# A change to a kernel

A Trainium2 kernel in raw Bass. Each change is traced through the code before it is run; then its result is given, and at the end why.

## The inputs

From the reference program:

~~~python
D_MODEL = 1024
BATCH = 1
SEQ = 128
DEPTH = 2
DEC_BATCH = 1
DEC_SEQ = 512
PAST_LEN = 128
GRID_W = 64
POOL_WINDOWS = (2, 4, 8, 16)
POOL_GROUPS = 4
POOL_GC = 128
POOL_WIDTH = POOL_GROUPS * POOL_GC
NA_HEADS = 8
NA_HEAD_DIM = 64
NA_WIDTH = NA_HEADS * NA_HEAD_DIM
NA_WIN_ROWS = 8
NA_WIN_COLS = 16
MLA_HEADS = 8
MLA_NOPE_DIM = 64
MLA_ROPE_DIM = 32
MLA_V_DIM = 64
MLA_QK_DIM = MLA_NOPE_DIM + MLA_ROPE_DIM
MLA_Q_LORA = 384
MLA_KV_LORA = 256
MLA_WIDTH = MLA_HEADS * MLA_V_DIM
N_BRANCHES = 3
BRANCH_WIDTH = 512
IN_SPLIT_SIZES = (POOL_WIDTH, NA_WIDTH, NA_WIDTH, NA_WIDTH, MLA_Q_LORA, MLA_KV_LORA, MLA_ROPE_DIM, N_BRANCHES * D_MODEL)
IN_COLS = POOL_WIDTH + 3 * NA_WIDTH + MLA_Q_LORA + MLA_KV_LORA + MLA_ROPE_DIM + N_BRANCHES * D_MODEL
N_GROUPS = 4
EXPERTS_PER_GROUP = 4
N_EXPERTS = N_GROUPS * EXPERTS_PER_GROUP
TOP_K = 2
EXPERT_FF = 256
ROPE_BASE = 10000.0
EPS = 1e-6
Q_BLOCK = 128
NEG_INF = -1e30
kernel_name = 'hybrid_diffusion_prefix_step'
~~~

The reference program's inputs, by name, type and shape:

~~~text
x_prompt: float32 [1, 128, 1024]
x_sample: float32 [1, 512, 1024]
cache_na_k: float32 [1, 2, 128, 8, 64]
cache_na_v: float32 [1, 2, 128, 8, 64]
cache_mla_ckv: float32 [1, 2, 128, 256]
cache_mla_kpe: float32 [1, 2, 128, 32]
c: float32 [1, 1024]
c_ctx: float32 [1024]
w_mod: float32 [2, 1024, 6144]
b_mod: float32 [2, 6144]
g_pre_mix: float32 [2, 1024]
g_post_mix: float32 [2, 1024]
g_pre_ffn: float32 [2, 1024]
g_post_ffn: float32 [2, 1024]
w_in: float32 [2, 1024, 5792]
w_pool: float32 [2, 4, 128, 128]
pool_scale: float32 [2, 512]
na_rpb: float32 [2, 8, 15, 31]
mla_q_norm: float32 [2, 384]
mla_w_uq: float32 [2, 384, 768]
mla_kv_norm: float32 [2, 256]
mla_w_ukv: float32 [2, 256, 1024]
w_branch: float32 [2, 3, 512, 1024]
w_out: float32 [2, 1024, 1024]
w_group_router: float32 [2, 1024, 4]
w_expert_router: float32 [2, 1024, 16]
w_exp_gate: float32 [2, 16, 1024, 256]
w_exp_up: float32 [2, 16, 1024, 256]
w_exp_down: float32 [2, 16, 256, 1024]
~~~

## The kernel

This version passes the check below. Parts that the changes do not touch are left out, as marked.

~~~python
import concourse.bass as bass
from concourse import mybir
from contextlib import ExitStack
F32 = mybir.dt.float32
F32R = mybir.dt.float32r
U32 = mybir.dt.uint32
ALU = mybir.AluOpType
ACT = mybir.ActivationFunctionType
AX_X = mybir.AxisListType.X
ds = bass.ds
P = 128
D = 1024
KD = D // P
N_CTX, N_LAT = 128, 512
T = N_CTX + N_LAT
TT = T // P
N_CACHE = 128
KEYS = T + N_CACHE
KT = KEYS // P
DEPTH = 2
# ... lines 21 to 31 left out
LOW = QL + KVL + RD
MOD = 6 * D
NMOD = MOD // 512
MT, MW = 2, 256
# ... lines 36 to 43 left out
PADT = 8 + N_CTX + 16 + N_LAT + 8
# ... lines 45 to 51 left out
NPAIR = 3
NUNIT = 6
UNIT = 2048
# ... lines 55 to 61 left out
GROUPS = [(c, n) for c in range(2) for n in BRANCHES]
MERGE = [(m, n) for c, n in GROUPS for m in range(4 * c, 4 * c + 4)]
LAST = MERGE[-1]
# ... lines 65 to 68 left out
N_NA, N_ML, N_IN = 2, 4, 6
# ... lines 70 to 130 left out
    for key, u, n, release in chunks:
# ... lines 132 to 139 left out
def bass_hybrid_step(nc, x0, k_cache_t, v_cache, ckv_cache_t, kpe_cache_t, c_t, mod_aux, w_mod, w_in, w_pool,
# ... lines 141 to 144 left out
    PAIR_OF = {key: i % NPAIR for i, key in enumerate(jobs)}
    USE_OF = {key: i // NPAIR + 1 for i, key in enumerate(jobs)}
    UNIT_OF, FILL_OF, RELEASED = plan_ring(chunks)
    with ExitStack() as ctx:
        sems = []
        def sem(name):
            s = ctx.enter_context(nc.semaphore(name))
            sems.append(s)
            return s
        def sb(name, shape, dt=F32):
            return ctx.enter_context(nc.sbuf_tensor(name, shape, dt))
# ... lines 156 to 159 left out
        ring, ring_r = twins("ring", NUNIT * UNIT)
        hT, hT_r = twins("hT", KD * T)
        ysT, ysT_r = twins("ysT", 2 * NM * T)
# ... lines 163 to 167 left out
        r1, r1_r = twins("r1", R1_W)
        PART = KD * 256
        mid, mid_r = twins("mid", 4 * PART)
        LOW_W = QT * T + KVT * KEYS
        assert LOW_W + KEYS + 2 * LOW + 4 * T <= 4 * PART
        u_sb, u_sb_r = twins("u_sb", NM * PADT)
        extra = sb("extra", [P, 2 * MW])
# ... lines 175 to 180 left out
        def view(buf, at, n, **kw):
            v = buf[:, at:at + n]
            if kw:
                (name, size), = kw.items()
                v = v.rearrange(f"p ({name} z) -> p {name} z", **{name: size})
            return v
        low_t = view(mid, 0, LOW_W)
        kpeT = view(mid, LOW_W, KEYS)
        low_tm = view(mid, LOW_W + KEYS, 2 * LOW)
        pp = view(mid, LOW_W + KEYS + 2 * LOW, 4 * T)
# ... lines 191 to 215 left out
        probs = [view(pp, 0, T), view(pp, T, T), view(low_tm, 0, T)]
        probT = [view(pp, 2 * T, T), view(pp, 3 * T, T), view(low_tm, T, T)]
        assert 2 * T <= 2 * LOW
        na_probs = [view(mid, LOW_W + KEYS + i * 2 * NA_KEYS, 2 * NA_KEYS) for i in range(3)]
        na_probT = [view(mid, LOW_W + KEYS + (3 + i) * 2 * NA_KEYS, 2 * NA_KEYS) for i in range(2)]
        assert 10 * NA_KEYS <= 2 * LOW + 4 * T
        c_probs, c_probT = view(pp, 0, NH * P, h=NH), view(pp, 2 * T, NH * P, h=NH)
        yT = [None, view(ysT, 0, NM * T, m=NM), view(ysT, NM * T, NM * T, m=NM)]
        u_pad = view(u_sb, 0, NM * PADT, m=NM)
        sum_a = view(ysT, NM * T, PADT)
        sum_b = view(ysT, NM * T + PADT, PADT)
        mergedT = view(r1, 0, KD * T, k=KD)
        yT[0] = view(r1, 2 * KD * T, NM * T, m=NM)
        y_low = [view(r1_r, 2 * KD * T, NM * T, m=NM), view(ysT_r, 0, NM * T, m=NM), view(ysT_r, NM * T, NM * T, m=NM)]
        y_high = [view(u_sb_r, 0, NM * T, m=NM), view(r1_r, KD * T, NM * T, m=NM), view(r1_r, (KD + NM) * T, NM * T, m=NM)]
        sig = view(r1, (2 * KD + NM) * T, 2 * T, a=2)
        assert (2 * KD + NM + 2) * T <= KEPT
# ... lines 233 to 249 stand in the diff
        pro_aux = view(ysT, 0, 4 * 2 * MW, a=4)
        pro_st = view(mid, 0, 4 * MW, a=4)
        xg = view(r1, 0, 2 * D, a=2)
        xgT = view(r1, 2 * D, 2 * D, a=2)
        yo = view(r1, 10 * D, 2 * D, a=2)
        sil = view(r1, 12 * D, 2 * FF, a=2)
        hid = view(r1, 12 * D + 2 * FF, 2 * FF, a=2)
        gb2 = view(hT, 0, 2 * D, a=2)
        picks = [view(ysT, 2 * t * D, 2 * D, a=2) if t < 2 else view(r1, (0, 2, 10)[t - 2] * D, 2 * D, a=2) for t in range(TT)]
        assert 10 * D >= 2 * KD * T and 12 * D + 4 * FF <= R1_W
# ... lines 260 to 277 left out
        ss, ssx, rs, rstd = sm(8), sm(8), sm(8), sm(8)
# ... lines 279 to 311 left out
        pair = [ctx.enter_context(nc.psum_tensor(f"pair{i}", [P, 1024], F32)) for i in range(NPAIR)]
# ... lines 313 to 318 left out
        mod_rows = nc.dram_tensor("mod_rows", [2, MOD], F32).ap()
        h2_rows = nc.dram_tensor("h2_rows", [T, D], F32).ap()
        expert_out = nc.dram_tensor("expert_out", [NB * BLOCK, D], F32).ap()
        consts_in, x_loaded, x_stored, cv_in, cv_ready = (
            ctx.enter_context(nc.semaphore(n)) for n in ("consts_in", "x_loaded", "x_stored", "cv_in", "cv_ready"))
        pro_in = [ctx.enter_context(nc.semaphore(f"pro_in{i}")) for i in range(4)]
        pro_aux_in, pro_filled, pro_step, pro_rows, pro_stored, pro_bc_in, x_squared = (
            ctx.enter_context(nc.semaphore(n)) for n in ("pro_aux_in", "pro_filled", "pro_step", "pro_rows", "pro_stored", "pro_bc_in", "x_squared"))
# ... lines 327 to 329 left out
        filled = [sem(f"filled{i}") for i in range(NPAIR)]
        freed = [sem(f"freed{i}") for i in range(NPAIR)]
        landed = [sem(f"landed{i}") for i in range(NUNIT)]
        aux_in = [sem(f"aux_in{i}") for i in range(2)]
        mod_row, bc_in = sem("mod_row"), sem("bc_in")
        mod_stored = [sem(f"mod_stored{i}") for i in range(2)]
        bias_in, bias_masked, caches_in, small_in, kpe_in = (sem(n) for n in ("bias_in", "bias_masked", "caches_in", "small_in", "kpe_in"))
        pooled, pool_step, kpe_copied = (sem(n) for n in ("pooled", "pool_step", "kpe_copied"))
        dve_step, act_step = sem("dve_step"), sem("act_step")
        ms_ready, root_ready = sem("ms_ready"), sem("root_ready")
        h_ready = sem("h_ready")
        high_ready, parts_ready, h_high_ready, h_parts_ready, g_high_ready, g_parts_ready = (
            sem(n) for n in ("high_ready", "parts_ready", "h_high_ready", "h_parts_ready", "g_high_ready", "g_parts_ready"))
        low_sq, low_ms, low_root, low_scaled = sem("low_sq"), sem("low_ms"), sem("low_root"), sem("low_scaled")
        caches_out, kpe_out = sem("caches_out"), sem("kpe_out")
        q_ready = sem("q_ready")
        c_shifted, c_exped, c_scaled = sem("c_shifted"), sem("c_exped"), sem("c_scaled")
# ... lines 347 to 352 stand in the diff
            sem(n) for n in ("routed_a", "routed_b", "chosen", "slots_ready", "marks_ready", "blocks_ready"))
        id_ready, ran_on = sem("id_ready"), sem("ran_on")
        xg_in = [sem(f"xg_in{i}") for i in range(2)]
        picked = [sem(f"picked{i}") for i in range(TT)]
        up_in = [sem(f"up_in{i}") for i in range(2)]
        down_in = [sem(f"down_in{i}") for i in range(2)]
        t_filled, t_freed, h_filled, sil_ready, hid_ready, y_filled, y_read = (
            sem(n) for n in ("t_filled", "t_freed", "h_filled", "sil_ready", "hid_ready", "y_filled", "y_read"))
        yo_stored = [sem(f"yo_stored{i}") for i in range(2)]
        rows_zeroed = sem("rows_zeroed")
        gated, normed, added = sem("gated"), sem("normed"), sem("added")
        mixed, sq3, ms3, root3 = (sem(n) for n in ("mixed", "sq3", "ms3", "root3"))
        assert [s.num for s in sems] == list(range(sems[0].num, sems[-1].num + 1))
        def pair_for(eng, key):
            if USE_OF[key] > 1:
                eng.wait_ge(freed[PAIR_OF[key]], USE_OF[key] - 1)
            return pair[PAIR_OF[key]]
        def await_job(eng, key):
            eng.wait_ge(filled[PAIR_OF[key]], USE_OF[key])
            return pair[PAIR_OF[key]]
        def await_read(eng, key):
            eng.wait_ge(freed[PAIR_OF[key]], USE_OF[key])
        def await_summed(eng, i):
            m, n = MERGE[i]
            done = sum(b == n for _, b in MERGE[:i + 1])
            if n == BRANCHES[0]:
                await_read(eng, ("branch", m, n))
            else:
                eng.wait_ge(merged if n == BRANCHES[-1] else summed, done)
        def await_landed(eng, key):
            eng.wait_ge(landed[UNIT_OF[key]], 16 * FILL_OF[key])
        def ring_view(buf, key, k, n):
            return view(buf, UNIT_OF[key] * UNIT, k * n, k=k)
        def half_source(eng, i):
            key, a, _ = HALVES[i]
            await_landed(eng, key)
            if i >= N_WIN:
                return ring_view(ring, key, KD, 256)
            return ring_view(ring, key, KD, 512)[:, :, a * 256:(a + 1) * 256]
        def half_parts(i):
            if i >= N_WIN:
                return gate_high[i % 2], ring_view(ring_r, HALVES[i][0], KD, 256)
            return w_high[i % 2], w_low[i % 2]
# ... lines 396 to 401 stand in the diff
            return v.rearrange("p (c r) -> p c r", r=ROWS)
        def columns_of(v):
            return v.rearrange("p (r c) -> p c r", r=ROWS)
        def grid_rows(buf, t):
            lat = buf[:, 1:TT, :].rearrange("p t n -> p (t n)").rearrange("p (t k c r) -> p r k t c", t=TT - 1, k=KD, r=ROWS)
# ... lines 407 to 412 left out
        def _(sp):
# ... lines 414 to 423 left out
            sp.dma_start(x_res, x0).then_inc(x_stored, 16)
# ... lines 425 to 428 left out
            def load_rows(signal):
                for g in range(2):
                    for i, c0 in enumerate((D, 0)):
                        sp.dma_start(bc1[g][:, i, :], mod_rows[g:g + 1, c0:c0 + D].partition_broadcast(P)).then_inc(signal, 16)
            sp.wait_ge(pro_stored, 16 * MT)
            load_rows(pro_bc_in)
            with sp.Fori(0, DEPTH) as L:
                def src(key):
# ... lines 437 to 448 left out
                    if kind == "ukv":
                        return w_ukv[ds(L, 1)].rearrange("a (k p) n -> p (a k) n", p=P)
                    if kind == "uq":
                        return w_uq[ds(L, 1)].rearrange("a (k p) n -> p (a k) n", p=P)
                    if kind == "gate":
                        c0 = G_AT + key[2] * D + key[1] * 512 + key[3] * 256
                        return wl[:, :, c0:c0 + 256]
                    if kind == "branch":
                        w = w_branch[ds(L, 1)].rearrange("a n (k p) d -> p (a n k) d", p=P)
                        return w[:, 4 * key[2]:4 * key[2] + 4, key[1] * 512:(key[1] + 1) * 512]
                    w = w_out[ds(L, 1)].rearrange("a (k p) n -> p (a k) n", p=P)
                    return w[:, :, key[1] * 256:(key[1] + 1) * 256]
                def zero_spare_blocks():
                    spare_blocks = expert_out.rearrange("(b p) d -> b p d", p=P)
                    n_zeroed = (NB - spare) - L * (NB - spare - 1)
                    with sp.Fori(0, n_zeroed) as b:
# ... lines 465 to 470 stand in the diff
                        n = stored[0]
                        j = MODS[n][0]
                        sp.wait_ge(mod_row, MT * (n + 1))
                        for i in range(MT):
                            at_ = j * 512 + i * MW
                            sp.dma_start(mod_rows[:, at_:at_ + MW], modst[n][32 * i:32 * i + 2]).then_inc(mod_stored[n % 2], 16)
                        stored[0] += 1
                for key, _, _, _ in chunks:
                    for before, release in RELEASED[key]:
# ... lines 480 to 483 left out
                        if before[0] == "mod":
                            store_mods(before[1])
                    s = src(key)
                    k, n = s.shape[1], s.shape[2]
# ... lines 488 to 493 stand in the diff
                        if mod_before(n) is not None:
                            store_mods(mod_before(n))
                        if n == 0:
                            await_job(sp, ("u", NM - 1))
                        if n == N_NA:
                            sp.wait_ge(o_freed, NM)
                        if n == N_IN:
                            store_mods(n - 1)
                            await_mod_stored(sp, n - 1)
                            await_job(sp, ("gate", *LAST))
                        for i in range(MT):
                            sp.dma_start(aux[n][32 * i:32 * i + 2].rearrange("r (a n) -> r a n", a=2),
                                         mod_aux[ds((L + ahead) % DEPTH, 1)][:, j:j + 1].rearrange("a b r (s i n) -> i (a b r) s n", s=2, i=MT)[i])\
# ... lines 507 to 510 left out
                with sp.Fori(0, n_pairs) as it:
                    for s in range(2):
# ... lines 513 to 516 left out
                        for w, at_ in ((w_gate, 0), (w_up, 2048)):
                            sp.dma_start(w13[s][:, at_:at_ + 2048].rearrange("p (k f) -> p k f", k=KD),
                                         w[ds(L * NE + e, 1)].rearrange("a (k p) f -> p (a k) f", p=P)).then_inc(up_in[s], 16)
                        sp.wait_ge(y_filled, it * 2 + (s + 1))
                        sp.dma_start(w2s[s].rearrange("p (k f) -> p k f", k=FT),
                                     w_down[ds(L * NE + e, 1)].rearrange("a (k p) f -> p (a k) f", p=P)).then_inc(down_in[s], 16)
                store_mods(NMOD - 1)
                for n in (NMOD - 2, NMOD - 1):
                    await_mod_stored(sp, n)
                sp.wait_ge(picked[TT - 1], 32)
                load_rows(bc_in)
                for t in range(TT):
                    if t < TT - 1:
                        sp.wait_ge(added, t + 1)
                    else:
                        sp.wait_ge(x2_new, TT + 1)
                    sp.dma_start(x_res[t * P:(t + 1) * P, :], x2[:, t, :]).then_inc(x_stored, 16)
# ... lines 534 to 539 left out
            sp.wait_ge(x_stored, 16 + DEPTH * 16 * TT)
        @block.scalar
        def _(act):
# ... lines 543 to 556 left out
            with act.Fori(0, DEPTH) as L:
# ... lines 558 to 571 left out
                def split_high(i):
# ... lines 573 to 575 left out
                    nc.scalar.copy(half_parts(i)[0], w).then_inc(high_ready, 1)
                def branch_high(g):
                    key = ("branch", *GROUPS[g])
                    await_landed(act, key)
                    if g:
                        c, n = GROUPS[g - 1]
                        await_job(act, ("gate", 4 * c + 3, n))
                    nc.scalar.copy(branch_parts(g)[0], ring_view(ring, key, NM, 512)).then_inc(b_high_ready, 1)
                def branch_input_high(n):
                    for m in range(NM):
                        nc.scalar.copy(y_high[n][:, m, :], yT[n][:, m, :]).then_inc(y_high_ready, 1)
# ... lines 587 to 600 left out
                act.wait_ge(x_stored, L * (16 * TT) + 16)
# ... lines 602 to 604 left out
                for m in range(NM):
                    ps = await_job(act, ("nk", m))
                    nc.scalar.copy(nkT[:, m, 0:3 * P], ps[:, TMID:TMID + 3 * P])
                    nc.scalar.copy(nkT[:, m, 4 * P:6 * P], ps[:, TMID + 3 * P:TMID + T]).then_inc(freed[PAIR_OF[("nk", m)]], 1)
# ... lines 609 to 633 left out
                for t in range(TT):
                    ps = await_job(act, ("low", t))
                    nc.scalar.activation(pp[:, 0:QL], ps[:, LMID:LMID + QL], ACT.Square,
                                         accum_out=ss2[:, 2 * t:2 * t + 1])
                    nc.scalar.activation(pp[:, QL:QL + KVL], ps[:, LMID + QL:LMID + QL + KVL], ACT.Square,
                                         accum_out=ss2[:, 2 * t + 1:2 * t + 2]).then_inc(low_sq, 1)
# ... lines 640 to 643 left out
                    nc.scalar.copy(ltm[:, t % 2, :], ps[:, LMID:LMID + LOW]).then_inc(freed[PAIR_OF[("low", t)]], 1)
                    if t == 0:
                        await_read(act, ("low", 0))
# ... lines 647 to 651 left out
                def attend_context(kind, n, scale):
# ... lines 653 to 655 left out
                    nc.scalar.copy(c_probT, ps[:, :].rearrange("p (h c) -> p h c", h=NH)).then_inc(freed[PAIR_OF[(kind + "c", 1)]], 1)
                na_units, ml_units = attention_steps("na"), attention_steps("ml")
                NU = len(na_units)
                def neighbourhood():
                    for i in range(NU + LAG_PV):
                        j = i - LAG_PT
                        if 0 <= j < NU:
# ... lines 663 to 668 left out
                            nc.scalar.copy(na_probT[j % 2][:, 0:w], ps[:, 0:w]).then_inc(freed[PAIR_OF[("nat", j)]], 1)
                        if i < NU:
                            w = na_width(na_units[i][1])
                            for a in range(2):
# ... lines 673 to 677 left out
                                ins = nc.scalar.activation(own, own, ACT.Exp, scale=-1.0, bias=na_negm[i % 3][:, a:a + 1],
                                                           accum_out=na_rsum[i % 3][:, a:a + 1])
                            ins.then_inc(exped, 1)
                def latent():
                    for i in range(len(ml_units) + LAG_PV):
                        j = i - LAG_PT
                        if 0 <= j < len(ml_units):
# ... lines 685 to 689 left out
                            nc.scalar.copy(probT[j % 3], ps[:, 0:T]).then_inc(freed[PAIR_OF[("mlt", j)]], 1)
                        if i < len(ml_units):
                            await_read(act, ("mls", i))
                            nc.scalar.activation(probs[i % 3], probs[i % 3], ACT.Exp, scale=-1.0,
                                                 bias=negms[i % 3], accum_out=rsums[i % 3]).then_inc(exped, 1)
                        if i % 3 == 1 and i // 3 < KD:
                            k = i // 3
                            nc.scalar.copy(g_high[k], h_t[:, k, :]).then_inc(g_high_ready, 1)
# ... lines 698 to 700 left out
                for t in range(KT):
                    ps = await_job(act, ("vm", t))
                    nc.scalar.copy(vm[:, t, :], ps[:, 0:512]).then_inc(freed[PAIR_OF[("vm", t)]], 1)
                await_mod_stored(act, 1)
                for m in range(NM):
                    ps = await_job(act, ("kn", m))
                    nc.scalar.copy(kT[0:HD, 2 * m, :], ps[0:HD, KMID:KMID + KEYS])
                    nc.scalar.copy(kT[0:HD, 2 * m + 1, :], ps[HD:P, KMID:KMID + KEYS]).then_inc(freed[PAIR_OF[("kn", m)]], 1)
                attend_context("ml", 2, QKD ** -0.5)
                latent()
                act.wait_ge(pv_done, NU + len(ml_units) // 2)
                split_high(N_WIN)
                act.wait_ge(o_freed, NM)
# ... lines 714 to 719 stand in the diff
                        await_summed(act, i - 2)
                    nc.scalar.activation(sig[:, i % 2, :], ps[:, MID:MID + T], ACT.Sigmoid)\
                        .then_inc(freed[PAIR_OF[("gate", m, n)]], 1)
                    if i % 2 and N_WIN + 2 + i // 2 < len(HALVES):
                        split_high(N_WIN + 2 + i // 2)
# ... lines 725 to 727 left out
                    if i % 4 == 2 and i // 4 + 1 < len(GROUPS):
                        branch_high(i // 4 + 1)
                    if i == POOL_AT:
                        for g in range(NM):
                            ps = await_job(act, ("pool", g))
# ... lines 733 to 753 stand in the diff
                    nc.scalar.copy(h2T[:, t % 2, :], ps[:, :]).then_inc(freed[PAIR_OF[("ht", t)]], 1)
                def root(t, count):
                    act.wait_ge(ms3, count)
# ... lines 757 to 769 stand in the diff
                    if t:
                        tail_transposed(t - 1)
                tail_transposed(TT - 1)
                await_mod_stored(act, N_IN)
                await_mod_stored(act, N_IN + 1)
                for g in range(2):
                    act.dma_start(gb2[:, g, :], mod_rows[g:g + 1, 5 * D:6 * D].partition_broadcast(P)).then_inc(gb_in, 16)
# ... lines 777 to 788 left out
                with act.Fori(0, n_pairs) as it:
                    for s in range(2):
                        act.wait_ge(h_filled, it * 2 + (s + 3))
                        nc.scalar.activation(sil[:, s, :], pair[1][:, s * 512:s * 512 + FF], ACT.Silu).then_inc(sil_ready, 1)
                        act.wait_ge(y_filled, it * 2 + (s + 3))
                        act.wait_ge(yo_stored[s], it * 16 + 16)
                        nc.scalar.copy(yo[:, s, :], (pair[2], opair)[s][:, :]).then_inc(y_read, 1)
# ... lines 796 to 801 left out
                for t in range(TT):
# ... lines 803 to 805 left out
                    nc.scalar.activation((hT, ysT)[t % 2][:, 4 * D:5 * D], picks[t][:, 0, :], ACT.Square,
                                         accum_out=ss[:, t:t + 1]).then_inc(sq3, 1)
# ... lines 808 to 813 left out
                act.wait_ge(x2_new, TT + 1)
                await_mod_stored(act, NMOD - 1)
                token_squares(TT - 1)
                act.wait_ge(root3, 3 * TT)
                act.wait_ge(x_squared, L * TT + 2 * TT)
# ... lines 819 to 822 left out
        def _(dve):
# ... lines 824 to 826 left out
            for i in range(4):
                dve.wait_ge(pro_filled, i + 1)
                for j in range(MT):
                    own = slice(32 * j, 32 * j + 2)
                    V.scalar_tensor_tensor(out=pro_st[own, i, :], in0=pair[i // 2][own, (i % 2) * 512:(i % 2) * 512 + MW],
                                           scalar=float(i // 2), in1=pro_aux[own, i, 0:MW],
                                           op0=ALU.add, op1=ALU.add).then_inc(pro_step, 1)
                dve.wait_ge(pro_step, MT * (i + 1))
                for j in range(MT):
                    own = slice(32 * j, 32 * j + 2)
                    V.tensor_tensor(pro_st[own, i, :], pro_st[own, i, :], pro_aux[own, i, MW:2 * MW], ALU.mult).then_inc(pro_rows, 1)
            dve.wait_ge(x_squared, TT)
            dve.wait_ge(pro_bc_in, 64)
            with dve.Fori(0, DEPTH) as L:
                steps = [0]
                def link(ins):
                    ins.then_inc(dve_step, 1)
                    steps[0] += 1
                    dve.wait_ge(dve_step, steps[0])
                def mod_rows_of(n):
                    ps = await_job(dve, ("mod", n))
                    dve.wait_ge(aux_in[n % 2], 16 * MT * (n // 2 + 1))
                    if mod_before(n) is not None:
                        await_mod_stored(dve, mod_before(n))
# ... lines 851 to 857 left out
                    for i in range(MT):
                        own = slice(32 * i, 32 * i + 2)
                        V.tensor_tensor(modst[n][own], modst[n][own], aux[n][own, MW:2 * MW], ALU.mult).then_inc(mod_row, 1)
                def split_low(i):
                    dve.wait_ge(high_ready, i + 1)
                    w = half_source(dve, i)
                    high, low = half_parts(i)
                    V.tensor_tensor(low, w, high, ALU.subtract).then_inc(parts_ready, 1)
                def branch_low(g):
                    dve.wait_ge(b_high_ready, g + 1)
                    key = ("branch", *GROUPS[g])
                    await_landed(dve, key)
                    high, low = branch_parts(g)
                    V.tensor_tensor(low, ring_view(ring, key, NM, 512), high, ALU.subtract).then_inc(b_parts_ready, 1)
# ... lines 872 to 876 left out
                V.tensor_scalar(rs[:, 0:TT], ssx[:, 0:TT], 1.0 / D, EPS, ALU.mult, ALU.add).then_inc(ms_ready, 1)
                dve.wait_ge(root_ready, 1)
                link(V.reciprocal(rstd[:, 0:TT], rs[:, 0:TT]))
                for t in range(TT):
# ... lines 881 to 885 left out
                    V.tensor_tensor(hb[:, t % 2, :], hb[:, t % 2, :], rows[:, 1, :], ALU.add).then_inc(h_ready, 1)
                dve.wait_ge(x_stored, L * (16 * TT) + 16)
# ... lines 888 to 924 left out
                for t in range(TT):
                    dve.wait_ge(low_sq, t + 1)
                    V.tensor_scalar(rs2[:, 2 * t:2 * t + 1], ss2[:, 2 * t:2 * t + 1], 1.0 / QL, EPS, ALU.mult, ALU.add)
                    V.tensor_scalar(rs2[:, 2 * t + 1:2 * t + 2], ss2[:, 2 * t + 1:2 * t + 2], 1.0 / KVL, EPS,
                                    ALU.mult, ALU.add).then_inc(low_ms, 1)
                    dve.wait_ge(low_root, t + 1)
                    link(V.reciprocal(rstd2[:, 2 * t:2 * t + 2], rs2[:, 2 * t:2 * t + 2]))
                    await_read(dve, ("low", t))
# ... lines 933 to 936 left out
                    if t:
# ... lines 938 to 944 left out
                        last = V.tensor_tensor(kp, kp, rot, ALU.add)
# ... lines 946 to 953 left out
                def attend_context(kind, n, n_mod):
                    ps = await_job(dve, (kind + "c", 0))[:, :].rearrange("p (h c) -> p h c", h=NH)
                    link(V.reduce_max(c_max, ps, AX_X))
                    V.tensor_tensor(c_probs, ps, by_head(c_max), ALU.subtract).then_inc(freed[PAIR_OF[(kind + "c", 0)]], 1)
# ... lines 958 to 971 left out
                def neighbourhood(n_mod):
# ... lines 973 to 992 left out
                    for i in range(NU + LAG_PV):
# ... lines 994 to 1001 left out
                        if done >= 0 and na_units[done][1] == TT - 2:
                            m = na_units[done][0]
                            at_ = m % 2 * 512
# ... lines 1005 to 1010 left out
                def latent(n_mod):
                    def maxima(i):
# ... lines 1013 to 1015 left out
                        V.tensor_scalar(probs[i % 3], ps[:, MID:MID + T], -QKD ** -0.5, MOST, ALU.mult, ALU.min,
                                        accum_out=negms[i % 3]).then_inc(freed[PAIR_OF[("mls", i)]], 1)
# ... lines 1018 to 1022 left out
                    for i in range(len(ml_units) + LAG_PV):
# ... lines 1024 to 1032 left out
                        if i % 3 == 2 and i // 3 < KD:
                            k = i // 3
                            dve.wait_ge(g_high_ready, k + 1)
                            V.tensor_tensor(g_low[:, k, :], h_t[:, k, :], g_high[k], ALU.subtract).then_inc(g_parts_ready, 1)
# ... lines 1037 to 1044 left out
                for h in range(NH):
# ... lines 1046 to 1053 left out
                    V.tensor_tensor(qT[HD:QKD, h, N_CTX:T], qT[HD:QKD, h, N_CTX:T], swapped[HD:QKD], ALU.add)\
                        .then_inc(q_ready, 1)
                    dve.wait_ge(q_ready, h + 1)
                attend_context("ml", 2, N_NA)
                latent(N_NA + 1)
                split_low(N_WIN)
                mod_rows_of(N_ML + 1)
                await_mod_stored(dve, N_IN - 1)
# ... lines 1062 to 1068 stand in the diff
                    ins = V.tensor_tensor(mergedT[:, m, :] if first else sig[:, i % 2, :], ps[:, MID:MID + T], sig[:, i % 2, :], ALU.mult)
                    ins.then_inc(freed[PAIR_OF[("branch", m, n)]], 1)
                    if not first:
                        await_read(dve, ("branch", m, n))
                        ins = V.tensor_tensor(mergedT[:, m, :], mergedT[:, m, :], sig[:, i % 2, :], ALU.add)
                        ins.then_inc(merged if n == BRANCHES[-1] else summed, 1)
                    if i % 2 and N_WIN + 2 + i // 2 < len(HALVES):
                        split_low(N_WIN + 2 + i // 2)
                    if i == 0:
                        branch_input_low(2)
                    if i % 4 == 2 and i // 4 + 1 < len(GROUPS):
# ... lines 1080 to 1085 stand in the diff
                    dve.wait_ge(root3, count)
                    link(V.reciprocal(rstd[:, t:t + 1], rs[:, t:t + 1]))
                def logits(t):
                    ps = await_job(dve, ("lg", t))
                    V.tensor_copy(lg[:, t, :], ps[:, 0:LG]).then_inc(freed[PAIR_OF[("lg", t)]], 1)
                dve.wait_ge(gb_in, 32)
                dve.wait_ge(x2_in, 16)
# ... lines 1093 to 1109 stand in the diff
                logits(TT - 2)
                mod_rows_of(N_IN + 1)
                logits(TT - 1)
                await_read(dve, ("lg", TT - 1))
                def wide(v, n=EG):
# ... lines 1115 to 1123 left out
                V.tensor_tensor(e4, lgg, wide(gmax), ALU.subtract).then_inc(routed_a, 1)
# ... lines 1125 to 1135 left out
                V.tensor_tensor(m2, m2, m1, ALU.subtract).then_inc(routed_a, 1)
# ... lines 1137 to 1140 left out
                V.tensor_tensor(chs, ch1, ch2, ALU.add).then_inc(chosen, 1)
# ... lines 1142 to 1163 left out
                for t in range(TT):
                    last = V.scalar_tensor_tensor(out=slots[:, t, :], in0=blk_start, scalar=float(BLOCK),
# ... lines 1166 to 1201 left out
                def transposed(b, s):
                    dve.wait_ge(t_filled, b + 3)
                    V.tensor_copy(xgT[:, s, :], pair[0][:, :]).then_inc(t_freed, 1)
# ... lines 1205 to 1219 left out
                dve.wait_ge(gb_in, 64)
# ... lines 1221 to 1227 left out
                for t in range(TT):
# ... lines 1229 to 1235 left out
                    V.tensor_tensor(x2[:, t, :], x2[:, t, :], a, ALU.add).then_inc(added if t < TT - 1 else x2_new, 1)
                dve.wait_ge(x2_new, TT + 1)
# ... lines 1238 to 1241 left out
        def _(pool):
# ... lines 1243 to 1245 left out
            with pool.Fori(0, DEPTH) as L:
                steps = [0]
                def link(ins):
                    ins.then_inc(pool_step, 1)
                    steps[0] += 1
                    pool.wait_ge(pool_step, steps[0])
                for t in range(TT - 2):
                    if t == 1:
                        pool.wait_ge(x_stored, L * (16 * TT) + 16)
# ... lines 1255 to 1274 left out
                for g, w in enumerate(POOL_W):
                    u = u_pad[:, g, :]
                    link(G.tensor_tensor(sum_a[:, 1:PADT], u[:, 0:PADT - 1], u[:, 1:PADT], ALU.add))
                    cur, nxt, lo, hi = sum_a, sum_b, 1, PADT
                    for d in (1, 2, 4)[:g]:
                        link(G.tensor_tensor(nxt[:, lo + d:hi - d], cur[:, lo:hi - 2 * d], cur[:, lo + 2 * d:hi], ALU.add))
# ... lines 1281 to 1286 left out
                    G.tensor_tensor(u[:, C_AT:L_AT + N_LAT], nxt[:, C_AT:L_AT + N_LAT], u[:, C_AT:L_AT + N_LAT],
                                    ALU.subtract).then_inc(pooled, 1)
                    pool.wait_ge(pooled, g + 1)
                await_job(pool, ("vm", 0))
                await_read(pool, ("lowt", TT - 1))
                pool.wait_ge(caches_in, 80)
                await_mod_stored(pool, 1)
                for h in range(NH):
                    G.tensor_copy(kT[HD:QKD, h, :], kpeT[HD:QKD, :]).then_inc(kpe_copied, 1)
                await_read(pool, ("list", 0))
                pool.wait_ge(h2_stored, 16 * TT)
                pool.wait_ge(blocks_ready, 1)
                n_pairs = pool.value_load(pair_count[0:1], min_val=1, max_val=NB // 2)
                with pool.Fori(0, n_pairs) as it:
                    for s in range(2):
                        pool.wait_ge(t_filled, it * 2 + (s + 1))
                        pool.sem_inc(ran_on, 1)
                        G.tensor_copy(src_id[s], src_ids[:, ds(it * 2 + s, 1)]).then_inc(id_ready, 1)
                        pool.wait_ge(id_ready, it * 2 + (s + 1))
                        pool.sem_inc(ran_on, 1)
                        pool.indirect_dma_start(xg[:, s, :], None, h2_rows,
# ... lines 1308 to 1324 left out
        def _(pe):
# ... lines 1326 to 1336 left out
            with pe.Fori(0, DEPTH) as L:
                def chunk(key, k, n):
                    await_landed(pe, key)
                    return ring_view(ring, key, k, n)
                def mm(out, lhsT, rhs, first, last):
                    return nc.tensor.matmul(out, lhsT, rhs, start=first, stop=last, skip_group_check=True)
# ... lines 1343 to 1350 left out
                def three_products(out, w_parts, x_parts, first, last):
                    for j, (a, b) in enumerate(((0, 0), (0, 1), (1, 0))):
                        ins = mm(out, w_parts[a], x_parts[b], first and j == 0, last and j == 2)
                    return ins
# ... lines 1355 to 1372 left out
                def turned(key, pieces):
                    ps = pair_for(pe, key)
                    for s, a in pieces:
                        last = nc.tensor.transpose(ps[0:s.shape[1], a:a + P], s, ident)
                    last.then_inc(filled[PAIR_OF[key]], 1)
# ... lines 1378 to 1437 left out
                def neighbourhood(n_mod):
                    heads = [slice(a * HD, (a + 1) * HD) for a in range(2)]
                    def scores(i):
# ... lines 1441 to 1443 left out
                        if t < TT - 2:
                            first, step = ((1, 1), (2, 2), (4, 1))[t]
                            at_ = (t + 1) * P
# ... lines 1447 to 1449 left out
                        else:
                            at_ = T - P
# ... lines 1452 to 1462 left out
                    def values(i):
# ... lines 1464 to 1467 left out
                        w, at_, pT = na_width(t), m % 2 * 512 + t * P, na_probT[i % 2]
# ... lines 1469 to 1547 left out
                def branch_split(m, n, g):
# ... lines 1549 to 1554 left out
                    last.then_inc(filled[PAIR_OF[("branch", m, n)]], 1)
                def pool_products():
                    pe.wait_ge(small_in, 80)
                    pe.wait_ge(pooled, NM)
                    for g in range(NM):
                        ps = pair_for(pe, ("pool", g))
                        wg = wpool_sb[:, g * P:(g + 1) * P]
                        mm(ps[:, 1024 - T:512], wg, u_pad[:, g, C_AT:C_AT + N_CTX], True, True)
                        mm(ps[:, 512:1024], wg, u_pad[:, g, L_AT:L_AT + N_LAT], True, True)\
                            .then_inc(filled[PAIR_OF[("pool", g)]], 1)
                pe.wait_ge(g_parts_ready, KD)
                for i, (m, n) in enumerate(MERGE):
                    c, g = m // 4, i // 4
                    channels_split(("gate", m, n), HALF_OF[(("gate", c, n, m % 4 // 2), m % 4 // 2)], m % 2 * P, by_channel)
                    if i % 4 == 0:
                        pe.wait_ge(b_parts_ready, g + 1)
                        pe.wait_ge(y_parts_ready, (BRANCHES.index(n) + 1) * NM)
# ... lines 1572 to 1588 stand in the diff
                    for k in range(KD):
                        last = mm(ps[:, 0:LG], h2T[:, t % 2, k * P:(k + 1) * P], router_sb[:, k * LG:(k + 1) * LG],
                                  k == 0, k == KD - 1)
                    last.then_inc(filled[PAIR_OF[("lg", t)]], 1)
                def count_chosen(_):
# ... lines 1594 to 1596 left out
                    mm(ps[:, 0:TT * NE], tri, cf, True, True)
                    mm(ps[:, 128:128 + TT * NE], ones, cf, True, True).then_inc(filled[PAIR_OF[("cnt", 0)]], 1)
                def list_tokens(_):
                    pe.wait_ge(marks_ready, 1)
                    ps = pair_for(pe, ("list", 0))
                    for i in range(2 * TT):
                        last = mm(ps[:, 0:NB], at_place[:, i, :], in_block[:, i, :], i == 0, i == 2 * TT - 1)
                    last.then_inc(filled[PAIR_OF[("list", 0)]], 1)
                steps_of = {"list": list_tokens, "y": out_tile, "ht": tail_turn, "lg": tail_logits, "mod": modulate, "cnt": count_chosen}
# ... lines 1606 to 1658 left out
def kernel(**inputs):
# ... lines 1660 to 1674 left out
    aux = np.stack([a["b_mod"].reshape(DEPTH, NMOD, 512), gains.reshape(DEPTH, NMOD, 512)], 2).reshape(DEPTH, NMOD, 1, 1024)
# ... lines 1676 to 1737 left out
~~~

## The check

Each version is built for the chip and then run in the instruction-level simulator with its race detector on. The run must end, and the outputs must be finite and agree with the reference within bounds. A version can fail by a data race, a semaphore race, a deadlock, NaN or inf, wrong values, a read of memory that it has not written, or a refusal by the build. The simulator fills memory that was never written with NaN and refuses most reads of bytes that still belong to an earlier tile.

## Change 1, to the kernel above

~~~diff
--- before.py
+++ after.py
@@ -233,17 +233,20 @@
         x2 = view(r1, KD * T, TT * D, t=TT)
         gb1 = view(u_sb, 0, 2 * D, a=2)
         bc2 = view(r1, 10 * D, 4 * D, a=4)
-        yb = view(pp, 0, 2 * D, a=2)
-        h2 = view(ysT, 0, TT * D, t=TT)
-        h2T = view(low_t, 0, 2 * D, a=2)
+        yb = view(hT, 4 * D, D)
+        h2 = view(mid, 2 * D, 2 * D, a=2)
+        h2T = view(mid, 0, 2 * D, a=2)
+        merged_high, merged_low = view(ysT_r, 0, KD * T, k=KD), view(r1_r, 0, KD * T, k=KD)
+        out_high = [view(mid_r, 2 * PART, 2 * PART), view(hT_r, 0, 2 * PART)]
+        assert 2 * PART <= 4 * D and 4 * D <= 2 * PART
         squares = view(r1, 14 * D, D)
         tail = (2 * KD + NM + 4) * T
         st_ml = view(r1, KEPT + 2 * T, MW)
         assert NH * T + NH * KEYS + KT * 512 <= KEPT and tail + 512 <= R1_W
         aux_na, aux_ml = view(ysT, NM * T + 2 * PADT, 2 * MW), view(extra, 0, 2 * MW)
         st_in = view(r1, NQ_W + T_W, MW)
-        aux = [aux_na] * N_NA + [aux_ml] * (N_IN - N_NA) + [view(low_tm, 0, 2 * MW), view(low_t, 2 * D, 2 * MW)] * 3
-        modst = [st_in] * N_NA + [st_ml] * (N_IN - N_NA) + [view(r1, tail, MW), view(pp, 2 * D, MW)] * 3
+        aux = [aux_na] * N_NA + [aux_ml] * (N_IN - N_NA) + [view(extra, 0, 2 * MW), view(u_sb, 2 * D, 2 * MW)] * 3
+        modst = [st_in] * N_NA + [st_ml] * (N_IN - N_NA) + [view(r1, tail, MW), view(r1, tail + MW, MW)] * 3
         w13 = [view(ring, (1 - s) * 6144, 4096) for s in range(2)]
         w2s = [view(ring, (1 - s) * 6144 + 4096, 2048) for s in range(2)]
         pro_w = [view(ring, i * SLOT, SLOT, k=KD) for i in range(3)] + [view(hT, 0, SLOT, k=KD)]
@@ -347,6 +350,8 @@
         biased, exped, scaled, pv_done, o_freed = (sem(n) for n in ("biased", "exped", "scaled", "pv_done", "o_freed"))
         y_high_ready, y_parts_ready, b_high_ready, b_parts_ready, summed = (
             sem(n) for n in ("y_high_ready", "y_parts_ready", "b_high_ready", "b_parts_ready", "summed"))
+        merged_high_ready, merged_parts_ready, out_high_ready, out_parts_ready = (
+            sem(n) for n in ("merged_high_ready", "merged_parts_ready", "out_high_ready", "out_parts_ready"))
         merged, x2_in, gb_in, bc2_in = sem("merged"), sem("x2_in"), sem("gb_in"), sem("bc2_in")
         x2_new, h2_ready, h2_stored = sem("x2_new"), sem("h2_ready"), sem("h2_stored")
         routed_a, routed_b, chosen, slots_ready, marks_ready, blocks_ready = (
@@ -396,6 +401,8 @@
         def branch_parts(g):
             key = ("branch", *GROUPS[g])
             return view(ring_r, (UNIT_OF[key] + 1) * UNIT, UNIT, k=NM), ring_view(ring_r, key, NM, 512)
+        def out_parts(i):
+            return out_high[i // 2][:, i % 2 * UNIT:(i % 2 + 1) * UNIT], view(ring_r, UNIT_OF[("out", i)] * UNIT, UNIT)
         def await_mod_stored(eng, n):
             eng.wait_ge(mod_stored[n % 2], 16 * MT * (n // 2 + 1))
         def by_columns(v):
@@ -465,6 +472,18 @@
                         sp.dma_start(spare_blocks[ds(b + spare, 1)].rearrange("a p d -> p (a d)"), zeros).then_inc(rows_zeroed, 16)
                     with sp.Fori(0, L * (NB - spare - 1) + 1):
                         sp.sem_inc(rows_zeroed, 16)
+                def load_tail_rows():
+                    sp.wait_ge(x_stored, L * (16 * TT) + 16)
+                    sp.dma_start(x2, x_res.rearrange("(t p) d -> p t d", p=P)).then_inc(x2_in, 16)
+                    sp.wait_ge(merged, KD)
+                    store_mods(N_IN - 1)
+                    for n in (N_IN - 2, N_IN - 1):
+                        await_mod_stored(sp, n)
+                    for g in range(2):
+                        sp.dma_start(gb1[:, g, :], mod_rows[g:g + 1, 2 * D:3 * D].partition_broadcast(P)).then_inc(gb_in, 16)
+                    for g in range(2):
+                        sp.dma_start(bc2[:, 2 * g, :], mod_rows[g:g + 1, 4 * D:5 * D].partition_broadcast(P)).then_inc(bc2_in, 16)
+                        sp.dma_start(bc2[:, 2 * g + 1, :], mod_rows[g:g + 1, 3 * D:4 * D].partition_broadcast(P)).then_inc(bc2_in, 16)
                 stored = [0]
                 def store_mods(upto):
                     while stored[0] <= upto:
@@ -488,6 +507,8 @@
                     sp.dma_start(ring_view(ring, key, k, n), s).then_inc(landed[UNIT_OF[key]], 16)
                     if key[0] == "uq":
                         zero_spare_blocks()
+                    if key == ("out", 3):
+                        load_tail_rows()
                     if key[0] == "mod":
                         n = key[1]
                         j, ahead = MODS[n]
@@ -714,6 +735,12 @@
                 branch_input_high(1)
                 branch_high(0)
                 split_high(N_WIN + 1)
+                def merge_high(k):
+                    act.wait_ge(merged, k + 1)
+                    nc.scalar.copy(merged_high[:, k, :], mergedT[:, k, :]).then_inc(merged_high_ready, 1)
+                def out_rounded(i):
+                    await_landed(act, ("out", i))
+                    nc.scalar.copy(out_parts(i)[0], view(ring, UNIT_OF[("out", i)] * UNIT, UNIT)).then_inc(out_high_ready, 1)
                 for i, (m, n) in enumerate(MERGE):
                     ps = await_job(act, ("gate", m, n))
                     if i >= 2:
@@ -733,21 +760,21 @@
                             nc.scalar.mul(yT[0][:, g, :], ps[:, 1024 - T:1024], psc[:, g:g + 1]).then_inc(freed[PAIR_OF[("pool", g)]], 1)
                         await_read(act, ("pool", NM - 1))
                         branch_input_high(0)
-                await_job(act, ("gate", *LAST))
-                act.wait_ge(x_stored, L * (16 * TT) + 16)
-                act.dma_start(x2, x_res.rearrange("(t p) d -> p t d", p=P)).then_inc(x2_in, 16)
-                act.wait_ge(merged, KD)
-                await_mod_stored(act, 1)
-                for g in range(2):
-                    act.dma_start(gb1[:, g, :], mod_rows[g:g + 1, 2 * D:3 * D].partition_broadcast(P)).then_inc(gb_in, 16)
-                for n in (N_IN - 2, N_IN - 1):
-                    await_mod_stored(act, n)
-                for g in range(2):
-                    act.dma_start(bc2[:, 2 * g, :], mod_rows[g:g + 1, 4 * D:5 * D].partition_broadcast(P)).then_inc(bc2_in, 16)
-                    act.dma_start(bc2[:, 2 * g + 1, :], mod_rows[g:g + 1, 3 * D:4 * D].partition_broadcast(P)).then_inc(bc2_in, 16)
+                    if i == len(MERGE) - 4:
+                        await_job(act, ("branch", *MERGE[i - 1]))
+                        for k in range(4):
+                            merge_high(k)
+                    if i > len(MERGE) - 4:
+                        merge_high(m - 1)
+                    if i == len(MERGE) - 2:
+                        out_rounded(0)
+                out_rounded(1)
+                merge_high(KD - 1)
+                out_rounded(2)
+                out_rounded(3)
                 def tail_transposed(t):
                     act.wait_ge(h2_ready, t + 1)
-                    act.dma_start(h2_rows[t * P:(t + 1) * P, :], h2[:, t, :]).then_inc(h2_stored, 16)
+                    act.dma_start(h2_rows[t * P:(t + 1) * P, :], h2[:, t % 2, :]).then_inc(h2_stored, 16)
                     ps = await_job(act, ("ht", t))
                     if t >= 2:
                         await_job(act, ("lg", t - 2))
@@ -757,13 +784,12 @@
                     nc.scalar.activation(rs[:, t:t + 1], rs[:, t:t + 1], ACT.Sqrt).then_inc(root3, 1)
                 for t in range(TT):
                     ps = await_job(act, ("y", t))
-                    if t >= 2:
-                        act.wait_ge(x2_new, t - 1)
-                    nc.scalar.activation(yb[:, t % 2, :], ps[:, :], ACT.Square, accum_out=ss[:, t:t + 1]).then_inc(sq3, 1)
+                    if t:
+                        act.wait_ge(sq3, 2 * t)
+                    nc.scalar.activation(squares, ps[:, :], ACT.Square, accum_out=ss[:, t:t + 1]).then_inc(sq3, 1)
                     root(t, 2 * t + 1)
                     act.wait_ge(x2_new, t + 1)
-                    if t >= 1:
-                        act.wait_ge(sq3, 2 * t)
+                    act.wait_ge(sq3, 2 * t + 1)
                     nc.scalar.activation(squares, x2[:, t, :], ACT.Square,
                                          accum_out=ss[:, t:t + 1]).then_inc(sq3, 1)
                     root(t, 2 * t + 2)
@@ -1062,7 +1088,18 @@
                 branch_input_low(1)
                 branch_low(0)
                 split_low(N_WIN + 1)
+                def merge_low(k):
+                    dve.wait_ge(merged_high_ready, k + 1)
+                    V.tensor_tensor(merged_low[:, k, :], mergedT[:, k, :], merged_high[:, k, :], ALU.subtract)\
+                        .then_inc(merged_parts_ready, 1)
+                def out_remainder(i):
+                    dve.wait_ge(out_high_ready, i + 1)
+                    await_landed(dve, ("out", i))
+                    high, low = out_parts(i)
+                    V.tensor_tensor(low, view(ring, UNIT_OF[("out", i)] * UNIT, UNIT), high, ALU.subtract).then_inc(out_parts_ready, 1)
                 for i, (m, n) in enumerate(MERGE):
+                    if i == len(MERGE) - 1:
+                        merge_low(m - 1)
                     ps = await_job(dve, ("branch", m, n))
                     await_read(dve, ("gate", m, n))
                     first = n == BRANCHES[0]
@@ -1080,6 +1117,16 @@
                         branch_low(i // 4 + 1)
                     if i == POOL_AT:
                         branch_input_low(0)
+                    if i == len(MERGE) - 4:
+                        for k in range(4):
+                            merge_low(k)
+                    if len(MERGE) - 4 < i < len(MERGE) - 1:
+                        merge_low(m - 1)
+                    if i == len(MERGE) - 2:
+                        out_remainder(0)
+                merge_low(KD - 1)
+                for i in range(1, 4):
+                    out_remainder(i)
                 def inverse_root(t, count):
                     dve.wait_ge(sq3, count)
                     V.tensor_scalar(rs[:, t:t + 1], ss[:, t:t + 1], 1.0 / D, EPS, ALU.mult, ALU.add).then_inc(ms3, 1)
@@ -1093,17 +1140,22 @@
                 for t in range(TT):
                     g = min(t, 1)
                     inverse_root(t, 2 * t + 1)
-                    V.scalar_tensor_tensor(out=yb[:, t % 2, :], in0=pair[PAIR_OF[("y", t)]][:, :], scalar=rstd[:, t:t + 1],
+                    V.scalar_tensor_tensor(out=yb, in0=pair[PAIR_OF[("y", t)]][:, :], scalar=rstd[:, t:t + 1],
                                            in1=gb1[:, g, :], op0=ALU.mult, op1=ALU.mult)\
                         .then_inc(freed[PAIR_OF[("y", t)]], 1)
                     await_read(dve, ("y", t))
-                    V.tensor_tensor(x2[:, t, :], x2[:, t, :], yb[:, t % 2, :], ALU.add).then_inc(x2_new, 1)
+                    V.tensor_tensor(x2[:, t, :], x2[:, t, :], yb, ALU.add).then_inc(x2_new, 1)
                     inverse_root(t, 2 * t + 2)
                     if t == 0:
                         dve.wait_ge(bc2_in, 64)
-                    link(V.scalar_tensor_tensor(out=h2[:, t, :], in0=x2[:, t, :], scalar=rstd[:, t:t + 1],
+                    else:
+                        dve.wait_ge(x2_new, t + 1)
+                    if t >= 2:
+                        await_job(dve, ("ht", t - 2))
+                        dve.wait_ge(h2_stored, 16 * (t - 1))
+                    link(V.scalar_tensor_tensor(out=h2[:, t % 2, :], in0=x2[:, t, :], scalar=rstd[:, t:t + 1],
                                                 in1=bc2[:, 2 * g, :], op0=ALU.mult, op1=ALU.mult))
-                    V.tensor_tensor(h2[:, t, :], h2[:, t, :], bc2[:, 2 * g + 1, :], ALU.add).then_inc(h2_ready, 1)
+                    V.tensor_tensor(h2[:, t % 2, :], h2[:, t % 2, :], bc2[:, 2 * g + 1, :], ALU.add).then_inc(h2_ready, 1)
                     if t >= 2:
                         logits(t - 2)
                 mod_rows_of(N_IN)
@@ -1572,17 +1624,27 @@
                     branch_split(m, n, g)
                     if i == POOL_AT:
                         pool_products()
-                pe.wait_ge(merged, KD)
                 def out_tile(t):
                     ps = pair_for(pe, ("y", t))
-                    for i in range(4):
-                        w = chunk(("out", i), KD, 256) if t == 0 else ring_view(ring, ("out", i), KD, 256)
+                    def out_columns(at_, n, w):
                         for k in range(KD):
-                            last = mm(ps[:, i * 256:(i + 1) * 256], mergedT[:, k, t * P:(t + 1) * P], w[:, k, :], k == 0, k == KD - 1)
+                            if t == 0 and at_ == 0:
+                                pe.wait_ge(merged_parts_ready, k + 1)
+                            last = three_products(ps[:, at_:at_ + n], [x[:, k, t * P:(t + 1) * P] for x in (merged_high, merged_low)],
+                                                  [x[:, k] for x in w], k == 0, k == KD - 1)
+                        return last
+                    if t == 0:
+                        for i in range(4):
+                            pe.wait_ge(out_parts_ready, i + 1)
+                            last = out_columns(i * 256, 256, [x.rearrange("p (k n) -> p k n", k=KD) for x in out_parts(i)])
+                    else:
+                        for i in range(2):
+                            low = view(ring_r, UNIT_OF[("out", 2 * i)] * UNIT, 2 * UNIT)
+                            last = out_columns(i * 512, 512, [x.rearrange("p (a k n) -> p k a n", a=2, k=KD) for x in (out_high[i], low)])
                     last.then_inc(filled[PAIR_OF[("y", t)]], 1)
                 def tail_turn(t):
                     pe.wait_ge(h2_ready, t + 1)
-                    turned(("ht", t), [(h2[:, t, k * P:(k + 1) * P], k * P) for k in range(KD)])
+                    turned(("ht", t), [(h2[:, t % 2, k * P:(k + 1) * P], k * P) for k in range(KD)])
                 def tail_logits(t):
                     await_read(pe, ("ht", t))
                     ps = pair_for(pe, ("lg", t))
~~~

### Trace

**1. The hunks in order.**
- Views: `yb` becomes hT[4096:5120], `h2` two tiles at mid[2048:4096], `h2T` mid[0:2048]. New `merged_high` (ysT), `merged_low` (r1[0:5120]) and `out_high` (mid[4096:8192], hT[0:4096]). Late `aux` move to extra and u_sb[2048:2560], odd late `modst` to r1[tail+256].
- Four new semaphores in `sems`, and `out_parts`.
- SP: `load_tail_rows` after chunk `("out", 3)`, taking over the x2, gb1 and bc2 loads.
- ACT: `merge_high` and `out_rounded`; the old loads are removed; the h2 store reads `h2[:, t % 2, :]`; both squares use `squares`.
- DVE: `merge_low`, `out_remainder`, single `yb`, `h2[:, t % 2, :]` with new waits.
- PE: `out_tile` makes three products, and `tail_turn` reads slot t % 2.

**2. Does merged_high overwrite ysT while it is read?** ysT holds `y_low[1]` and `y_low[2]`. `assert_` aside, the input order (branch 1, 2, then 0) puts c=1, n=0 at i=20..23. The first `merge_high` runs at i=20 after `await_job(act, ("branch", *MERGE[i - 1]))`, that is branch 19, the last product over n=2. The Trainium skill's TensorE page says matmuls complete in program order, so all ysT reads are over. Closed, given that branch order; the BRANCHES line itself is left out.

**3. Is the in-place remainder ordered?** `merged_low[:, k]` covers the bytes of `mergedT[:, k]`. DVE waits `merged_high_ready >= k + 1`; ACT raises that after `act.wait_ge(merged, k + 1)` and after its own read. So DVE's add, ACT's read and DVE's overwrite form a chain. Input and output are aligned alike.

**4. Can the merge chain deadlock?** i=20: ACT copies k=0..3 on merged 4, reached in group 2; DVE follows with `merge_low` 0..3. i=21: ACT copies k=4 on merged 5, which DVE's i=20 add raises. i=22: k=5 on merged 6, then `out_rounded(0)`. i=23: DVE opens with `merge_low(6)`, needing ACT's copy at i=23, which needs merged 7 from DVE's i=22 and gate 23. Gate 23 on PE needs no DVE step of i=23. k=7 comes after the loop on both engines. No cycle. Whether out 0 can land by then rests on `plan_ring`, which is left out.

**5. The SP loads.** x2 is r1[5120:10240], over `y_high[1]` and `y_high[2]`, whose last reader is branch 19. SP reaches this only after the chunk `("out", 3)` has been admitted to its ring unit; the releasing job is in left-out code, so nothing printed contradicts the order. gb1 (u_sb[0:2048], over `y_high[0]`) and bc2 (r1[10240:14336], over `y_low[0]` and `sig`) follow `sp.wait_ge(merged, KD)`, by which time every branch product and sig read is over. The mod rows that `store_mods(N_IN - 1)` asks for are made before the DVE loop. The awaits for mods 4 and 5 cover the rows loaded.

Can `gb_in` 32 be met by gb2's increments? ACT issues gb2 after `tail_transposed(TT - 1)`, which needs h2 tiles made after DVE passed the wait for 32. Ordered.

**6. New aux and modst.** aux[7] ends at 2560, inside u_sb's 4*672 = 2688. Its load follows the tail loads if chunk mod 7 follows out 3; the chunk order is left out. modst[7] ends at tail+512, and `tail + 512 <= R1_W` is asserted.

**7. PE operands.** All parts are written through float32r views: ACT copies to `mid_r`, `hT_r`, `ysT_r`, and DVE subtracts into `ring_r`, `r1_r`. For t=0, each 256-column sum finishes before the next one starts in that bank, so the cleared bits spoil no open group. For t>0 each 512-column product fills one bank. All four `out_parts_ready` counts precede t=1. `out_high[1]` overwrites hT only after `merge_high(KD - 1)`, hence after all gate products.

**8. yb and squares.** yb is rewritten at t after `inverse_root(t, 2*t + 1)`. ACT's sq3 for that came after its `x2_new` wait for t, so the previous add has ended. `squares` is guarded by `act.wait_ge(sq3, 2 * t)` and `2 * t + 1`. Both close.

**9. h2 slots: does the reuse wait identify the right store?** h2 now has two slots. DVE at t>=2 does `await_job(dve, ("ht", t - 2))`, which covers PE's reads, and `dve.wait_ge(h2_stored, 16 * (t - 1))`, meant to cover the DMA of tile t-2. ACT issues `act.dma_start(h2_rows[...], h2[:, t % 2, :]).then_inc(h2_stored, 16)`, all on one semaphore.

Run t=2. DVE waits for h2_stored >= 16, meaning store 0. ACT issued store 0 at the end of its iteration 1 and went on without waiting for it: `tail_transposed` waits only for h2_ready, ht and, from t=2, lg. In iteration 2 ACT squares y 2, takes `root(2, 5)`, squares x2, takes `root(2, 6)` and enters `tail_transposed(1)`. There `act.wait_ge(h2_ready, 2)` is already satisfied, since DVE made tile 1 in its iteration 1. So store 1 is issued with no wait on store 0. DVE, after root3, comes to its wait at about the same time. Stores 0 and 1 can both be in flight, each adding sixteen separate increments to h2_stored.

**10. Does anything else order store 0 before store 1?** DVE's h2 write at t=1 has no h2_stored wait, as `if t >= 2` excludes it. PE's ht job concerns SBUF reads, not the DMA. ACT's printed lines have no h2_stored wait. Being on one queue is no order: the Trainium skill's DMA page says completion is not FIFO per issuing engine, and that with two DMAs in flight on one semaphore a wait for the first count can be met by the second one's early increments. It asks for one semaphore per slot in flight.

At t=3 the wait is for 32, with store 2 issuable while store 1 is open. At t=4 it is 48, with stores 2 and 3. The same defect recurs. If the wait passes early, DVE overwrites slot t % 2 while store t-2 still reads it.

**11. Was this wait safe elsewhere?** Pool's `h2_stored, 16 * TT` is the full total, which only completed stores can reach. The rotating buffers `yo_stored`, `xg_in`, `up_in` and `mod_stored` have one semaphore per slot; h2_stored alone is now awaited at a partial count.

**12. Weighing.** The merge chain, the remainder products and the tail loads close on printed lines, apart from the left-out ring plan. The partial wait on h2_stored can be met by increments of two different stores, from t=2 in the first layer. The possible overwrite of h2 is its consequence, so the semaphore fault is met first. The forecast is a semaphore race at `dve.wait_ge(h2_stored, 16 * (t - 1))`.

Verdict before the run: it fails with a semaphore race (chance of passing: 13 in 100).

### Result

The version failed with a semaphore race.

~~~text
SemaphoreRace: DVE (I-2572) waits for semaphore $189 h2_stored >= 16, which can be met by Activation (I-1378) (incremented it to 16) and also by Activation (I-1392) (incremented it to 32): on hardware the wait may pass after either.
~~~

## Trying a fix

Step 9 found it. DVE's `h2_stored >= 16` at t=2 wants store 0; Activation's I-1378 and I-1392 are likely stores 0 and 1, both in flight. ACT must order them; waiting before each store keeps Pool's total and adds no semaphore.

~~~diff
--- before.py
+++ after.py
@@ -775,4 +775,6 @@
                 def tail_transposed(t):
                     act.wait_ge(h2_ready, t + 1)
+                    if t:
+                        act.wait_ge(h2_stored, 16 * t)
                     act.dma_start(h2_rows[t * P:(t + 1) * P, :], h2[:, t % 2, :]).then_inc(h2_stored, 16)
                     ps = await_job(act, ("ht", t))
~~~

Store t is issued only after all 16 * t earlier increments, so DVE's wait for 16 * (t - 1) is met by stores 0 to t-2 alone, and later increments are ordered after those. ACT waits only on stores it has already issued, so no cycle arises. Pool still waits for 16 * TT. The remaining risk is a fault hidden behind this one, in the left-out ring plan or in the new places of `out_high` and `aux`. Chance of passing: 77 in 100.

The patched version passed the check.

The run confirms that no two tile stores raise `h2_stored` out of order any more; the patched version was not run on a chip. The patch cures the fault but orders more than needed: only one store is in flight, and ACT waits at its issue. "ACT must order them" is too strong: a semaphore per slot would also do, with Pool waiting for both. Even with one semaphore the wait before store 4 is not needed, since that store follows DVE's last partial wait through `h2_ready`.

## Why change 1 failed

The rule is the Trainium skill's DMA page: each engine's part of a DMA adds its own increments, so a partial total over two open stores does not identify the store that has landed. Before the change `h2[:, t, :]` gave each tile its own place, and Pool awaited the full total. A run on a chip could be harmed: DVE could overwrite a tile still being read, sending wrong rows to `h2_rows` (not run).

The trace in hindsight. The deciding step was 9, with step 10 removing any other order between the stores.

Step 11 is false in "h2_stored alone is now awaited at a partial count". The printed code also has `sp.wait_ge(added, t + 1)` and `dve.wait_ge(merged_high_ready, k + 1)`; among DMA semaphores, `dve.wait_ge(gb_in, 32)` stops at half of the 64 that DVE awaits later (step 5 shows why that is ordered), and `act.wait_ge(yo_stored[s], it * 16 + 16)` too is a running count, though one per slot.

Step 12 is false in that the merge chain and the remainder products close "on printed lines, apart from the left-out ring plan": the branch order of step 2 is left out too, and so are the places of `w_high` and `gate_high`, so that the printed lines do not show the bytes under `out_high[0]` to be free. Steps 2, 4, 5 and 6 rested in part on left-out lines (branch order, ring plan, chunk order). The patched version, which leaves those places alone, passed, and so settles those doubts for the simulator.

To carry over. When a wait counts only part of a semaphore that several DMAs raise, as a reuse wait may after a buffer is cut to rotating slots, check the DMAs that it does not count. Each must be ordered after the wait, or after the DMAs that the wait counts have landed. A semaphore per slot with at most one DMA open on it also removes the doubt, as the DMA page asks.
